# A change to a kernel

A Trainium2 kernel in raw Bass. Each change is traced through the code before it is run; then its result is given, and at the end why.

## The inputs

From the reference program:

~~~python
D_MODEL = 1024
BATCH = 1
SEQ = 256
DEPTH = 1
N_MEM = 256
D_MIX = D_MODEL
DN_HEADS = 4
DN_HEAD_DIM = 128
DN_WIDTH = DN_HEADS * DN_HEAD_DIM
CONV_WIDTH = 4
CHUNK = 64
S5_WIDTH = D_MIX - DN_WIDTH
S5_CH_PER_GROUP = 16
S5_GROUPS = S5_WIDTH // S5_CH_PER_GROUP
S5_STATE = 64
X_HEADS = 4
X_HEAD_DIM = D_MODEL // X_HEADS
D_FF = -(-8 * D_MODEL // (3 * 256)) * 256
EPS = 1e-6
OFF_Q = 0
OFF_K = OFF_Q + DN_WIDTH
OFF_V = OFF_K + DN_WIDTH
OFF_Z = OFF_V + DN_WIDTH
OFF_A = OFF_Z + DN_WIDTH
OFF_B = OFF_A + DN_HEADS
OFF_U = OFF_B + DN_HEADS
D_IN = OFF_U + S5_WIDTH
DEPTH_2 = 2
HEAD_DIM = 64
N_HEADS = D_MODEL // HEAD_DIM
N_SB_HEADS = N_HEADS // 2
N_MOBA_HEADS = N_HEADS - N_SB_HEADS
N_FOX_HEADS = N_HEADS
Q_BLOCK = 128
MOBA_BLOCK = 256
MOBA_TOPK = 3
ROPE_THETA = 10000.0
MEM_LEN = 256
XA_HEADS = 4
XA_HEAD_DIM = 64
XA_DIM = XA_HEADS * XA_HEAD_DIM
D_FF_2 = 2816
CONV_WIDTH_2 = 3
RMS_EPS = 1e-6
NEG_INF = -1e9
N_EVEN = (DEPTH_2 + 1) // 2
N_ODD = DEPTH_2 // 2
def setup_inputs(seed=0):
    out = dict(first_inputs(seed))
    for name, value in second_inputs(seed + 1).items():
        if name != "x":
            out[name + "_2"] = value
    return out
def setup_inputs(seed=0):
    import zlib
    import numpy as np
    out = dict(_drawn_inputs(seed))
    spreads = {}
    factors = {'norm_mix_g': 3.097,
     'dn_norm_g': 4.849,
     's5_a_re': 8.0,
     's5_a_im': 3.014,
     's5_b_re': 4.348,
     's5_b_im': 4.272,
     's5_c_re': 4.276,
     's5_c_im': 4.274,
     's5_log_dt': 3.15,
     's5_b_glu': 8.0,
     'norm_x_g': 8.0,
     'norm_mem_g': 8.0,
     'norm_ffn_g': 3.123,
     'norm_mix_g_2': 3.486,
     'norm_xa_g_2': 8.0,
     'norm_mem_g_2': 8.0,
     'norm_ffn_g_2': 2.951,
     'ffn_conv_b_2': 2.914,
     'final_norm_g_2': 2.791}
    for name, (base, spread) in spreads.items():
        noise = np.random.default_rng([zlib.crc32(name.encode()), seed]).standard_normal(out[name].shape)
        drawn = base * np.exp(spread * noise) if base else spread * noise
        out[name] = __import__('jax').numpy.asarray(drawn.astype(out[name].dtype))
    for name, factor in factors.items():
        out[name] = (out[name] * factor).astype(out[name].dtype)
    return out
~~~

## The kernel

This version passes the check below. Parts that the changes do not touch are left out, as marked.

~~~python
from contextlib import ExitStack
import numpy as np
import concourse.bass as bass
from concourse import mybir
P = 128
T = 256
D = 1024
KD = D // P
TT = T // P
F32, F32R, BF16, I32 = mybir.dt.float32, mybir.dt.float32r, mybir.dt.bfloat16, mybir.dt.int32
ACT = mybir.ActivationFunctionType
ALU = mybir.AluOpType
AX = mybir.AxisListType
EPS = 1e-6
NF = 22
# ... lines 16 to 29 left out
FIRST, _n = {}, 0
for _name, _kind, _k, _m in LINEARS:
    FIRST[_name] = _n
# ... lines 33 to 49 left out
MEM2B_AT = {6 + m: m for m in range(KD)}
# ... lines 51 to 109 left out
    def inc(self, label, *events, by=1):
        sem = self.sem(label)
        self.counts[label] += by
        for e in events:
            assert e not in self.events, e
            self.events[e] = (label, self.counts[label])
        return sem, by
    def at(self, event):
        if self.known is None:
            return self.sem("first_pass"), 1
        label, value = self.known[event]
        return self.sem(label), value
# ... lines 122 to 130 left out
def build(nc, io, known):
    with ExitStack() as ctx:
        sig = Signals(nc, ctx, known)
        inc, at, last = sig.inc, sig.at, sig.last
        def sb(name, shape, dt=F32):
            return ctx.enter_context(nc.sbuf_tensor(name, shape, dt))
        RAW = sb("w_raw", [P, RAW_SLOTS, 1024])
        WHI = sb("w_hi", [P, SPLIT_SLOTS, 1024], F32R)
        WLO = sb("w_lo", [P, SPLIT_SLOTS, 1024], F32R)
        H = sb("h", [P, KD, T])
        AH, AL = sb("a_hi", [P, KD, T], F32R), sb("a_lo", [P, KD, T], F32R)
        BH, BL = sb("b_hi", [P, KD, T], F32R), sb("b_lo", [P, KD, T], F32R)
        K1, V1 = sb("k1", [P, KD, T]), sb("v1", [P, TT, D])
        KM, VM = sb("k_mem2", [P, 2, 2, T]), sb("v_mem2", [P, 2, TT, T])
        PARS, CONS = sb("pars", [P, PAR_COLS]), sb("cons", [P, CON_COLS])
        BFC = sb("bf_consts", [P, 2, P], BF16)
        FOX_SEL = sb("fox_selector", [P, 16], BF16)
# ... lines 148 to 154 stand in the diff
        PS = ctx.enter_context(nc.psum_tensor("banks", [P, 8, 512], F32))
        bank = [PS[:, i, :] for i in range(8)]
# ... lines 157 to 165 left out
        def par(name, i=0, rows=slice(0, P), n=1):
            return PARS[rows, PAR[name] + i:PAR[name] + i + n]
# ... lines 168 to 172 left out
        def sel(h, lo, n, w=P):
# ... lines 174 to 180 left out
        A = (AH, AL)
        B = (BH, BL)
# ... lines 183 to 194 left out
        MEM1, MEM2 = area(12800, KD, T), area(14848, KD, T)
# ... lines 196 to 212 left out
        FS = area(9728, 6, T)
# ... lines 214 to 224 left out
        def _(sp):
            sp.dma_start(PARS[:], io["pars"]).then_inc(*inc("pars_landed", "pars", by=16))
            sp.dma_start(H[:], io["x"]).then_inc(*inc("x_landed", "x", by=16))
            for s in range(SLOTS):
# ... lines 229 to 235 left out
                if s == 5:
                    sp.dma_start(MEM1, io["mem1"]).then_inc(*inc("mem1_landed", "mem1", by=16))
                    sp.dma_start(MEM2, io["mem2"]).then_inc(*inc("mem2_landed", "mem2", by=16))
                if s == FIRST["ffn0"] + 8:
                    sp.wait_ge(*at(("h", "f0", 0)))
# ... lines 241 to 246 left out
            for c in range(2):
                m = slice(c * KD // 2, (c + 1) * KD // 2)
                sp.wait_ge(*at(("out", m.stop - 1)))
                sp.dma_start(io["out"][:, m, :], H[:, m, :]).then_inc(*inc("out_stored", ("stored", c), by=16))
            sp.wait_ge(*at(("stored", 1)))
        @block.tensor
        def _(pe):
# ... lines 254 to 265 left out
            def three(out, w, x, start, stop, weights_move=False, check=False):
                for n, (wi, xi) in enumerate(((0, 0), (0, 1), (1, 0))):
# ... lines 268 to 270 left out
            def blocks(s, b, n=1):
                c = slice(b * P, (b + n) * P)
# ... lines 273 to 279 stand in the diff
                order = [(k + 4) % 8 for k in range(8)] if name == "w_out" else range(K)
                for n, k in enumerate(order):
                    b = m * K + k
                    s = FIRST[name] + b // 8
                    if (m * K + n) % 8 == 0:
                        slot_ready(s)
                    if m == 0:
                        if sums:
                            sums(k)
                        pe.wait_ge(*at(x_ready(k)))
                    ins = three(out, blocks(s, b % 8), pair(x, k), n == 0, n == K - 1)
# ... lines 291 to 296 stand in the diff
                s = FIRST[name] + j
                slot_ready(s)
                for b in range(8 * j // w, 8 * (j + 1) // w):
# ... lines 300 to 302 left out
                    if nh == 0:
                        pe.wait_ge(*at(x_ready(k)))
                    for tt in range(TT):
# ... lines 306 to 308 left out
                        ev = ([("slot", s)] if b * w % 8 + w == 8 and tt == TT - 1 else [])
# ... lines 310 to 312 left out
            def tok(name, x, x_ready):
                for j in range(SHAPE[name][0] * SHAPE[name][1] // 8):
                    tok_slot(name, j, x, x_ready)
            def mean_square(tag, m, out=None):
                pe.wait_ge(*at(("sq", tag, m)))
                ins = mm(bank[2][:, 0:T] if out is None else out, con("ones_d", P), SQ[:, sq_slot(tag, m), :],
                         start=m == 0 and tag != "mem1", stop=m == KD - 1,
                         skip_group_check=tag in ("mem1", "mem2"))
                ins.then_inc(*inc("sums_done", ("sum", tag, m)))
            def rstd_cols(tag, src, b=bank[2]):
                pe.wait_ge(*at(("r", tag)))
# ... lines 324 to 332 stand in the diff
            def s5_turn():
                pe.wait_ge(*at("s5_bb"))
# ... lines 335 to 369 left out
            def delta_l2(i):
                if i == 0:
                    pe.wait_ge(*at(("rc", "mem1")))
# ... lines 373 to 446 left out
            for s, (name, j) in enumerate(STEPS):
                x, ready = {"w_in": (A, "x"), "m_k1": (B, "mem2b"), "m_v1": (B, "mem2b"), "m_k0": (A, "mem2a"),
# ... lines 449 to 525 left out
            def residual(name, x, x_ready):
                for m in range(KD):
                    fm(name, m, x, x_ready)
# ... lines 529 to 568 left out
            def values(tag, h, dims, v, causal, ready, probs):
                pe.wait_ge(*at(ready))
                grp = h // 2 if dims == 64 else h
                if dims == 256 or h % 2 == 0:
                    if grp >= 2:
                        pe.wait_ge(*at(("o_free", tag, grp - 2)))
                    elif tag == "moba":
                        pe.wait_ge(*at(("o_free", "sb", grp + 2)))
                o = bank[6 + grp % 2]
                for dt in range(max(1, dims // P)):
                    for kt in range(TT):
# ... lines 580 to 582 left out
                            o[:, dt * T + lo_t:(dt + 1) * T]
                        ins = mm(out, v[:, kt, c:c + min(dims, P)], probs(h, kt)[:, lo_t:T],
# ... lines 585 to 591 stand in the diff
                s = FIRST[name]
                for f in range(NF + 1):
                    if f < NF:
                        for g in range(2):
                            t = acc_take()
                            out = bank[t % 2][:, 0:T]
# ... lines 598 to 607 stand in the diff
                        pe.wait_ge(*at(("act_lo", tag, f - 1)))
                        for m in range(KD):
                            ins = three(bank[4 + m // 2][:, m % 2 * T:m % 2 * T + T], blocks(s, m),
                                        pair(B, (f - 1) % 3), f == 1 and m % 2 == 0, f == NF, check=True)
                            if f == NF and m % 2 and m < KD - 1:
                                ins.then_inc(*inc("product_done", (name, "bank", m // 2)))
                        ins.then_inc(*inc("product_done", ("slot", s), (name, "down", f - 1),
                                                      *([(name, "bank", 3)] if f == NF else [])))
                        s += 1
            ffn("ffn0", "f0")
            def sums_mx0(k):
                mean_square("fin1", k)
                mean_square("mx0", k, bank[3][:, 0:T])
# ... lines 621 to 637 left out
            for i in range(8 + 3):
                if i < 8:
# ... lines 640 to 648 left out
                    mm(s[:, T:T + P], KF[rows, tile, P:T], QF[rows, tile, P:T], start=False, stop=True,
                       skip_group_check=True).then_inc(*inc("scores_done", ("s", "sb", h)))
                if i >= 3:
                    values("sb", i - 3, 64, VF, True, ("sb_a", i - 3),
# ... lines 653 to 660 left out
                    mm(s[:, T:T + P], con("n_tri", P), M[:, T:T + P], start=False, stop=True,
                       skip_group_check=True).then_inc(*inc("turned_done", ("sb_cum", h)))
# ... lines 663 to 669 stand in the diff
            for name in ("fox_q", "fox_k"):
                for m in range(KD):
                    fm(name, m, A, lambda k: ("a_lo", "mx1", k),
                       (lambda k: mean_square("mx1", k)) if name == "fox_q" else None)
            fm("fox_f", 0, A, lambda k: ("a_lo", "mx1", k))
            rstd_cols("mx1", R)
            tok("fox_v", A, lambda k: ("a_lo", "mx1", k))
# ... lines 677 to 683 stand in the diff
            for m in range(KD):
                mean_square("fin2", m)
        @block.scalar
        def _(act):
            do = nc.scalar.activation
            done = [0]
            def ahead(s):
                while done[0] <= min(s + SPLIT_SLOTS - 1, SLOTS - 1):
                    n = done[0]
                    act.wait_ge(*at(("w_raw", n)))
                    if n >= SPLIT_SLOTS:
                        act.wait_ge(*at(("slot", n - SPLIT_SLOTS)))
                    do(WHI[:, n % SPLIT_SLOTS, :], RAW[:, n % RAW_SLOTS, :], ACT.Copy).then_inc(
# ... lines 697 to 702 left out
            def square(tag, m, src, ready, scale=1.0):
                act.wait_ge(*at(ready))
                if ("sq_used", tag, m) in sq_before:
                    act.wait_ge(*at(sq_before["sq_used", tag, m]))
                dst = SS if m == 0 and tag in SUMMED else SQ[:, sq_slot(tag, m), :]
                do(dst, src, ACT.Square, scale=scale).then_inc(*inc("squares", ("sq", tag, m)))
            def hi(tag, m, x, src, ready, after=None, key="a_hi"):
                act.wait_ge(*at(ready))
# ... lines 711 to 716 stand in the diff
                act.wait_ge(*at(("r_ln", tag)))
                do(dst, dst, ACT.Exp, scale=-0.5).then_inc(*inc("rstd", ("r", tag)))
# ... lines 719 to 721 left out
            def s5_trig():
                act.wait_ge(*at("s5_turns"))
                do(SMALL[:, 96:112], SMALL[:, 80:96], ACT.Abs).then_inc(*inc("s5_act", "s5_abs"))
                do(SMALL[:, 112:128], SMALL[:, 80:96], ACT.Sin, scale=SIN_2PI)
                do(SMALL[:, 144:160], SMALL[:, 80:96], ACT.Sin, scale=SIN_2PI / 2)
                act.wait_ge(*at("s5_abs"))
                do(SMALL[:, 128:144], SMALL[:, 96:112], ACT.Sin, scale=-SIN_2PI, bias=par("half_pi")).then_inc(
# ... lines 729 to 731 left out
            do(SMALL[:, 0:16], par("log_dt", n=16), ACT.Exp).then_inc(*inc("s5_act", "s5_dt"))
            do(SMALL[0:4, 504:505], par("a_log", rows=slice(0, 4)), ACT.Exp).then_inc(*inc("s5_act", "exp_a_log"))
            silu_set()
# ... lines 735 to 741 stand in the diff
            ahead(-1)
            ln_exp()
# ... lines 744 to 747 left out
            do(CIM, CIM, ACT.Copy, scale=-1.0).then_inc(*inc("s5_act", "s5_cneg"))
            def s5_tables(n):
# ... lines 750 to 753 left out
                do(ei_, TR, ACT.Sin, scale=SIN_2PI).then_inc(*inc("s5_act", ("s5_ei", n)))
                do(er_, TR, ACT.Abs).then_inc(*inc("s5_act", ("s5_eabs", n)))
                act.wait_ge(*at(("s5_eabs", n)))
                do(er_, er_, ACT.Sin, scale=-SIN_2PI, bias=half_pi_c).then_inc(*inc("s5_act", ("s5_e", n)))
            def conv_first(c):
                act.wait_ge(*at(("xs", c)))
                do(QKV[:, c, :], XS[:, c % 2, :], ACT.Copy, scale=par("conv_w", 36 + c)).then_inc(
                    *inc("conv_act", ("tap3", c)))
            def conv_silu(c):
                act.wait_ge(*at(("conv", c)))
                do(QKV[:, c, :], QKV[:, c, :], ACT.Silu).then_inc(*inc("conv_act", ("qkv", c)))
            def tok_out(name, nh, dst, i):
                w = min(SHAPE[name][1], 4) * P
                for tt in range(TT):
                    act.wait_ge(*at((name, nh, tt)))
                    freed = [("acc", ACC_OF[name] + 2 * nh + tt)] if nh == 0 or name == "x_v" else []
                    do(dst[:, tt, nh * w:(nh + 1) * w], tok_bank(name, nh, tt)[:, 0:w], ACT.Copy,
                       scale=RC[:, i, tt:tt + 1]).then_inc(*inc("tok_out", (name, "out", nh, tt), *freed))
# ... lines 772 to 786 left out
            def delta_l2_norm(i):
# ... lines 788 to 790 left out
                do(RN, turn[("l2", i)][0].rearrange("p (a b) -> p a b", a=2), ACT.Ln, bias=eps_c, scale=-1.0).then_inc(
                    *inc("delta_act", ("free", ("l2", i))))
                act.wait_ge(*last("delta_act"))
                do(RN, RN, ACT.Exp, scale=-0.5).then_inc(*inc("delta_act", ("rn", i)))
            def delta_gate_rows():
                act.wait_ge(*at("ab"))
                do(SMALL[0:4, 160:416], GATE[0:4, 0, :], ACT.Abs, bias=par("dt_bias", rows=slice(0, 4))).then_inc(
                    *inc("delta_act"))
                act.wait_ge(*last("delta_act"))
                do(SMALL[0:4, 160:416], SMALL[0:4, 160:416], ACT.Exp, scale=-1.0).then_inc(*inc("delta_act"))
# ... lines 801 to 813 left out
            def delta_ys(l):
                for half in range(2):
                    b = turn[("y", l, half)][0].rearrange("p (a b) -> p a b", a=4)
                    act.wait_ge(*at(("y", l, half)))
                    do(YB[:, 4 * half:4 * half + 4, :], b, ACT.Copy).then_inc(
                        *inc("delta_act", ("ys", l, half), ("free", ("y", l, half))))
            def delta_rhs():
                for half in range(2):
# ... lines 822 to 824 left out
                    for i in range(4):
                        h, c = 2 * half + i // 2, i % 2
                        ins = do(RHS[:, 2 * h + c, :], b[:, i * P:(i + 1) * P], ACT.Copy,
                                 scale=SMALL[:, 420 + 8 * c + 4 + h:420 + 8 * c + 5 + h])
                    ins.then_inc(*inc("delta_act", ("rhs", half), ("free", ("vt", half))))
                act.wait_ge(*at("kt"))
                for h in range(4):
                    ins = do(KDEC[:, h, :], turn["kt"][0][:, h * P:(h + 1) * P], ACT.Copy,
                             scale=SMALL[:, 436 + h:437 + h])
                ins.then_inc(*inc("delta_act", "kdec", ("free", "kt")))
            for s, (name, j) in enumerate(STEPS):
# ... lines 836 to 842 left out
                if s in MEM_SUMS_AT:
                    m = MEM_SUMS_AT[s]
                    square("mem2", m, MEM2[:, m, :], "mem2")
# ... lines 846 to 861 stand in the diff
                if s == 25:
                    act.wait_ge(*at("ab"))
# ... lines 864 to 872 left out
                if name in ("m_v0", "m_v1") and j == 1:
                    act.wait_ge(*at(("rc", "mem2")))
                    tok_out(name, 0, VM[:, int(name[3]), :, :], 2)
                if name == "x_v" and j % 4 == 3:
                    act.wait_ge(*at(("rc", "mem1")))
# ... lines 878 to 890 left out
            def glu_out(m):
# ... lines 892 to 894 left out
                do(SG[:, m, :], bank[t % 2][:, 0:T], ACT.Sigmoid,
                   bias=par("b_glu", m)).then_inc(*inc("delta_act", ("sg", m), ("acc", t)))
            def delta_on(i):
# ... lines 898 to 903 left out
                do(ORN[:, i % 2, :], ORN[:, i % 2, :], ACT.Exp, scale=-0.5).then_inc(*inc("delta_act", ("orn", i)))
            glu_out(0)
            act.wait_ge(*at("s1"))
            do(S1, turn["s1"][0].rearrange("p (a b) -> p a b", a=4), ACT.Copy).then_inc(
                *inc("delta_act", "s1s", ("free", "s1")))
            glu_out(1)
            for c in range(2):
# ... lines 911 to 913 left out
                do(OT[:, :, c * P:(c + 1) * P], turn[("o", c)][0].rearrange("p (a b) -> p a b", a=4),
                   ACT.Copy).then_inc(*inc("delta_act", ("ot", c), ("free", ("o", c))))
# ... lines 916 to 924 left out
            delta_on(3)
            for m in range(4):
# ... lines 927 to 938 stand in the diff
            def plain(name, K=8):
                for s in range(FIRST[name], FIRST[name] + K * SHAPE[name][1] // 8):
                    ahead(s)
            def attention(tag, heads, dims, causal, out0=0):
                ln_exp()
                for i in range(heads + 4):
# ... lines 945 to 957 left out
                    if 2 <= i < heads + 2:
# ... lines 959 to 963 left out
                        if causal:
                            do(PROBT[:, h % 2, 0, :], b[:, 0:T], ACT.Copy)
                            ins = do(PROBT[:, h % 2, 1, P:T], b[:, T + P:2 * T], ACT.Copy)
                        else:
                            ins = do(PROBT[:, h % 2, :, :], b[:, :].rearrange("p (a b) -> p a b", a=2), ACT.Copy)
                        ins.then_inc(*inc("probs_turned", ("pt", tag, h)))
            def values_hi(tag, h, dims, out0):
# ... lines 971 to 974 left out
                n = max(1, dims // P)
# ... lines 976 to 986 stand in the diff
                    if f < NF:
                        for g in range(2):
                            ahead(s)
                            s += 1
                            if conv is not None:
                                act.wait_ge(*at(("fs", tag, f, g)))
                                if f >= 2:
                                    act.wait_ge(*at(("fa", tag, f - 2)))
                                do(FC[:, 2 * (f % 2) + g, :], FS[:, 2 * (f % 3) + g, :], ACT.Identity,
                                   scale=par(f"cw{conv}", 88 + g * NF + f), bias=par(f"cb{conv}", g * NF + f)).then_inc(
                                    *inc("ffn_conv_first", ("fc", tag, f, g)))
                        buf = FS[:, 2 * (f % 3), :] if conv is None else FC[:, 2 * (f % 2), :]
                        act.wait_ge(*at(("fs", tag, f, 0) if conv is None else ("fcv", tag, f, 0)))
                        do(buf, buf, ACT.Silu).then_inc(*inc("ffn_silu", ("silu", tag, f)))
                    if f:
                        ahead(s)
                        s += 1
                    if f < NF:
                        act.wait_ge(*at(("fa", tag, f)))
                        if f >= 3:
# ... lines 1007 to 1023 stand in the diff
            do(MR2, MR2, ACT.Exp, scale=-0.5).then_inc(*inc("rstd", "mx0_second"))
            ahead(FIRST["ab_q"] + 1)
# ... lines 1026 to 1029 left out
            do(COS, COS, ACT.Sin, scale=-1.0, bias=half_pi_c).then_inc(*inc("rope_act", "cos"))
            plain("ab_q")
            plain("ab_k")
            tok_all("ab_v", VF, "mx0", 0)
            ln_exp()
            for i in range(8 + 4):
# ... lines 1036 to 1039 left out
                if i < 8:
                    h = i
                    act.wait_ge(*at(("s", "sb", h)))
                    if h >= 3:
                        act.wait_ge(*at(("o", "sb", h - 3)))
# ... lines 1045 to 1047 left out
                    do(a, a, ACT.Exp, scale=-1.0).then_inc(*inc("sb_act"))
                    act.wait_ge(*last("sb_act"))
                    do(a, a, ACT.Ln, bias=one_c).then_inc(*inc("sb_act", ("sb_ln", h)))
# ... lines 1051 to 1061 stand in the diff
            for s in range(2):
                ahead(FIRST["fox_v"] + s)
# ... lines 1064 to 1066 left out
            do(CK[0:96, :], CK[0:96, :], ACT.Exp, scale=-1.0).then_inc(*inc("rope_act"))
            act.wait_ge(*last("rope_act"))
# ... lines 1069 to 1079 stand in the diff
            done = [0]
            def ahead(s):
                while done[0] <= min(s + SPLIT_SLOTS - 1, SLOTS - 1):
                    n = done[0]
                    if not lo_on_pool(n):
                        dve.wait_ge(*at(("w_hi", n)))
                        v.tensor_tensor(WLO[:, n % SPLIT_SLOTS, :], RAW[:, n % RAW_SLOTS, :],
                                        WHI[:, n % SPLIT_SLOTS, :].bitcast(F32), ALU.subtract).then_inc(
                            *inc("w_lo_made", ("w_lo", n)))
                    done[0] += 1
# ... lines 1090 to 1102 stand in the diff
                    *inc("input_lo", (key[1], tag, m)))
            def acc_bank(t):
# ... lines 1105 to 1107 left out
            a_re, a_im = par("a_re", n=16), par("a_im", n=16)
            v.tensor_tensor(den, a_re, a_re, ALU.mult)
            step(v.tensor_tensor(SMALL[:, 208:224], a_im, a_im, ALU.mult))
# ... lines 1111 to 1122 stand in the diff
            def s5_channel_major():
                dve.wait_ge(*at("s5_turned"))
# ... lines 1125 to 1127 left out
            def s5_arg(n):
# ... lines 1129 to 1133 left out
                step(v.tensor_scalar(TI, TI, ROUND, None, ALU.subtract), label="s5_vec")
# ... lines 1135 to 1161 left out
            def conv(c):
                dve.wait_ge(*at(("tap3", c)))
                for j in (1, 2, 3):
# ... lines 1165 to 1168 left out
                    else:
                        ins.then_inc(*inc("conv_vec", ("conv", c)))
            dve.wait_ge(*at(("r", "x")))
            def w_in_out(m):
                dve.wait_ge(*at(("w_in", m)))
# ... lines 1174 to 1180 left out
                if 6 <= m < 16:
                    dve.wait_ge(*at(("conv", m - 6)))
# ... lines 1183 to 1192 left out
            def scaled(name, m, dst, r, scale=1.0):
                t = ACC_OF[name] + m
                dve.wait_ge(*at((name, m)))
                v.scalar_tensor_tensor(dst, acc_bank(t), scale, r, ALU.mult, ALU.mult).then_inc(
# ... lines 1197 to 1221 left out
            def delta_cols():
# ... lines 1223 to 1227 left out
                for half in range(2):
# ... lines 1229 to 1235 left out
                    v.tensor_tensor(SMALL[:, 436 + 2 * half:438 + 2 * half], g_last, COL[:, 2 * half:2 * half + 2],
                                    ALU.subtract).then_inc(*inc("delta_vec", ("dt_arg", half)))
# ... lines 1238 to 1268 left out
            def delta_first():
                for half in range(2):
                    hs = slice(4 * half, 4 * half + 4)
                    dve.wait_ge(*at(("bk", 0, half)))
                    v.tensor_tensor(XT[:, hs, :], id4, DT[:, hs, :], ALU.subtract).then_inc(
                        *inc("delta_vec", ("xt", 0, half)))
                    dve.wait_ge(*at(("y", 0, half)))
                    v.tensor_tensor(X[:, hs, :], id4, four(("y", 0, half)), ALU.subtract).then_inc(
                        *inc("delta_vec", ("x", 1, half), ("free", ("y", 0, half))))
            def delta_x(l):
                for half in range(2):
                    hs = slice(4 * half, 4 * half + 4)
                    dve.wait_ge(*at(("p1", l, half)))
                    if l < 6:
                        dve.wait_ge(*at(("p2", l, half)))
                        v.tensor_tensor(X[:, hs, :], X[:, hs, :], four(("p2", l, half)), ALU.subtract).then_inc(
# ... lines 1285 to 1309 stand in the diff
                    s5_arg(ARG_AT[s])
# ... lines 1311 to 1314 left out
                if name == "w_in":
# ... lines 1316 to 1390 left out
            def residual(name, tag, g):
                K, M = SHAPE[name]
                for m in range(KD):
                    ahead(FIRST[name] + (m * K + K - 1) // 8)
                    t = ACC_OF[name] + m
# ... lines 1396 to 1407 stand in the diff
                        h = i
                        o = 448 + 8 * (h % 2)
# ... lines 1410 to 1431 left out
            def values_lo(tag, h, dims, out0):
# ... lines 1433 to 1438 left out
                src = bank[6 + grp % 2][:, 0:n * T].rearrange("p (a b) -> p a b", a=n)
                v.tensor_tensor(BL[:, s, :], src, BH[:, s, :].bitcast(F32), ALU.subtract).then_inc(
# ... lines 1441 to 1451 left out
            def ffn(name, tag, tag_next, g_next, conv=None):
# ... lines 1453 to 1456 left out
                for f in range(NF + 1):
                    if f < NF:
# ... lines 1459 to 1483 left out
                        src = (FS[:, 2 * (f % 3), :], FS[:, 2 * (f % 3) + 1, :]) if conv is None else \
                            (FC[:, 2 * (f % 2), :], FC[:, 2 * (f % 2) + 1, :])
                        v.tensor_tensor(FA[:, f % 2, :], src[0], src[1], ALU.mult).then_inc(
# ... lines 1487 to 1490 left out
                    if f < NF:
                        dve.wait_ge(*at(("act_hi", tag, f)))
                        v.tensor_tensor(BL[:, f % 3, :], FA[:, f % 2, :], BH[:, f % 3, :].bitcast(F32),
                                        ALU.subtract).then_inc(*inc("ffn_act_lo", ("act_lo", tag, f)))
                for m in range(KD):
                    if m % 2 == 0:
# ... lines 1497 to 1508 stand in the diff
            step(v.tensor_tensor(MR2, MR1, bank[3][:, 0:T], ALU.mult))
            step(v.tensor_tensor(MR2, MR2, MR1, ALU.mult), "mx0_arg")
            ahead(FIRST["ab_q"])
# ... lines 1512 to 1515 left out
            step(v.tensor_scalar(RT, RT, ROUND, None, ALU.subtract))
# ... lines 1517 to 1520 left out
            v.tensor_tensor(R, MR1, MR2, ALU.mult).then_inc(*inc("vector_step", ("r", "mx0")))
# ... lines 1522 to 1528 left out
            dve.wait_ge(*at(("r", "mx0")))
# ... lines 1530 to 1597 left out
            dve.wait_ge(*at(("r", "fin2")))
            for m in range(KD):
                v.scalar_tensor_tensor(H[:, m, :], H[:, m, :], par("g2_fin", m), R[:], ALU.mult, ALU.mult).then_inc(
                    *inc("h_made", ("out", m)))
        @block.gpsimd
        def _(pool):
# ... lines 1604 to 1662 left out
            def lo_part(n):
                if lo_on_pool(n):
                    pool.wait_ge(*at(("w_hi", n)))
                    g.tensor_tensor(WLO[:, n % SPLIT_SLOTS, :], RAW[:, n % RAW_SLOTS, :],
                                    WHI[:, n % SPLIT_SLOTS, :].bitcast(F32), ALU.subtract).then_inc(
# ... lines 1668 to 1715 left out
def attention_inputs(tag):
# ... lines 1717 to 1721 left out
    if tag == "sb":
# ... lines 1723 to 1729 left out
for _name, _kind, _k, _m in LINEARS:
    ACC_OF[_name] = _n
    _n += 4 if _name == "x_v" else 2 if _kind == "tok" else 2 * NF if _kind == "ffn" else _m
# ... lines 1733 to 1739 stand in the diff
_reader = {}
for _t, _m in _seq:
    _sum = ("sum", _t, KD - 1 if _t in SUMMED else _m)
    if (_t, _m) == ("xa", 0):
        _reader.update({0: ("on", 2), 1: ("on", 3)})
    _buf = "summed" if _t in SUMMED and _m == 0 else sq_slot(_t, _m)
# ... lines 1746 to 1756 stand in the diff
def tok_blocks(w):
    k, m = w.shape
# ... lines 1759 to 1770 left out
def kernel(**inputs):
# ... lines 1772 to 1774 left out
    w_in = a["w_in"][0]
# ... lines 1776 to 1846 left out
~~~

## The check

Each version is built for the chip and then run in the instruction-level simulator with its race detector on. The run must end, and the outputs must be finite and agree with the reference within bounds. A version can fail by a data race, a semaphore race, a deadlock, NaN or inf, wrong values, a read of memory that it has not written, or a refusal by the build. The simulator fills memory that was never written with NaN and refuses most reads of bytes that still belong to an earlier tile.

## Change 1, to the kernel above

~~~diff
--- before.py
+++ after.py
@@ -148,7 +148,6 @@
         R, MR1, MR2 = (sb(n, [P, T])[:] for n in ("rstd", "mem_rstd1", "mem_rstd2"))
         RC = sb("rstd_cols", [P, 3, TT])
         SQ = sb("squares", [P, 2, T])
-        HG = sb("gained", [P, 2, T])
         SMALL = sb("small", [P, 512])
         ARENA_COLS = 18944
         ARENA = sb("arena", [P, ARENA_COLS])
@@ -273,7 +272,7 @@
                 return WHI[:, s % SPLIT_SLOTS, c], WLO[:, s % SPLIT_SLOTS, c]
             def pair(x, k, cols=slice(0, T)):
                 return x[0][:, k, cols], x[1][:, k, cols]
-            def fm(name, m, x, x_ready, sums=None):
+            def fm(name, m, x, x_ready, sums=None, whole_sum=None):
                 K = SHAPE[name][0]
                 t = acc_take()
                 out = bank[t % 2][:, 0:T]
@@ -291,6 +290,8 @@
                     ev = ([("slot", s)] if (m * K + n) % 8 == 7 else []) + ([(name, m)] if n == K - 1 else [])
                     if ev:
                         ins.then_inc(*inc("product_done", *ev))
+                if m == 0 and whole_sum:
+                    whole_mean_square(whole_sum)
             def tok_slot(name, j, x, x_ready):
                 K, M = SHAPE[name]
                 w = min(M, 4)
@@ -324,9 +325,7 @@
                 for tt in range(TT):
                     ins = tp(b[:, T + 32 * tt:T + 32 * tt + 32], src[0:32, tt * P:tt * P + P], ident[0:32, 0:32])
                 ins.then_inc(*inc("sums_done", ("rc_ps", tag)))
-            def whole_mean_square(tag, k):
-                if k < KD - 1:
-                    return
+            def whole_mean_square(tag):
                 pe.wait_ge(*at(("ssq", tag, KD - 1)))
                 mm(bank[2][:, 0:T], con("ones_d", P), SS, start=True, stop=True).then_inc(
                     *inc("sums_done", ("sum", tag, KD - 1)))
@@ -585,7 +584,7 @@
                                  start=kt == 0, stop=kt == TT - 1)
                 ins.then_inc(*inc("values_done", ("o", tag, h)))
             for m in range(KD):
-                fm("x_q", m, A, lambda k: ("a_lo", "xa", k), lambda k: whole_mean_square("xa", k))
+                fm("x_q", m, A, lambda k: ("a_lo", "xa", k), whole_sum="xa")
             attention("xa", 4, 256, QF, K1, V1, False)
             residual("x_o", B, lambda k: ("att_in", "xa", k))
             def ffn(name, tag):
@@ -598,10 +597,11 @@
                             slot_ready(s)
                             for k in range(KD):
                                 if f == 0 and g == 0:
-                                    whole_mean_square(tag, k)
                                     pe.wait_ge(*at(("a_lo", tag, k)))
                                 ins = three(out, blocks(s, k), pair(A, k), k == 0, k == KD - 1)
                             ins.then_inc(*inc("product_done", ("slot", s), (name, f, g)))
+                            if f == 0 and g == 0:
+                                whole_mean_square(tag)
                             s += 1
                     if f:
                         slot_ready(s)
@@ -663,7 +663,7 @@
             attention("moba", 8, 64, QF[:, 4:8, :], KF[:, 4:8, :], VF[:, :, 512:1024], True)
             residual("ab_o", B, lambda k: ("att_in", "sb" if k < 4 else "moba", k % 4))
             for m in range(2):
-                fm("m_q0", m, A, lambda k: ("a_lo", "xa0", k), lambda k: whole_mean_square("xa0", k))
+                fm("m_q0", m, A, lambda k: ("a_lo", "xa0", k), whole_sum="xa0")
             attention("xa0", 4, 64, QF, KM[:, 0, :, :], VM[:, 0, :, :], False)
             residual("m_o0", B, lambda k: ("att_in", "xa0", k))
             ffn("ffn1", "f1")
@@ -677,7 +677,7 @@
             attention("fox", 16, 64, QF, KF, VF, True, bias=True)
             residual("fox_o", B, lambda k: ("att_in", "fox", k))
             for m in range(2):
-                fm("m_q1", m, A, lambda k: ("a_lo", "xa1", k), lambda k: whole_mean_square("xa1", k))
+                fm("m_q1", m, A, lambda k: ("a_lo", "xa1", k), whole_sum="xa1")
             attention("xa1", 4, 64, QF, KM[:, 1, :, :], VM[:, 1, :, :], False)
             residual("m_o1", B, lambda k: ("att_in", "xa1", k))
             ffn("ffn2", "f2")
@@ -711,6 +711,11 @@
                 if after:
                     act.wait_ge(*at(after))
                 do(x[0][:, m, :], src, ACT.Copy).then_inc(*inc("input_hi", (key, tag, m)))
+            def hi_gained(tag, m, x, src, g, ready, after=None):
+                act.wait_ge(*at(ready))
+                if after:
+                    act.wait_ge(*at(after))
+                do(x[0][:, m, :], src, ACT.Copy, scale=par(g, m)).then_inc(*inc("input_hi", ("a_hi", tag, m)))
             def rstd(tag, dst, src=None, scale=1.0, rows=slice(0, P)):
                 act.wait_ge(*at(("sum", tag, KD - 1)))
                 do(dst, bank[2][:, 0:T] if src is None else src, ACT.Ln, bias=eps_c).then_inc(*inc("rstd", ("r_ln", tag)))
@@ -735,7 +740,7 @@
             s5_trig()
             for m in range(KD):
                 square("x", m, H[:, m, :], "x")
-                hi("x", m, A, HG[:, m % 2, :], ("hg", "x", m))
+                hi_gained("x", m, A, H[:, m, :], "g_mix", "x")
                 if m == 1:
                     ahead(-2)
                     act.wait_ge(*at("cons"))
@@ -846,16 +851,16 @@
                     square("mem1", m, MEM1[:, m, :], "mem1")
                 if s in MEM2B_AT:
                     m = MEM2B_AT[s]
-                    hi("mem2b", m, B, HG[:, m % 2, :], ("hg", "mem2b", m))
+                    hi_gained("mem2b", m, B, MEM2[:, m, :], "g2_mem1", "mem2")
                 if s == 15:
                     ln_exp()
                     rstd("mem2", MR2, bank[5][:, 0:T])
                     rstd("mem1", MR1, bank[5][:, T:2 * T])
                     silu_set()
                 for m in MEM2A_AT.get(s, ()):
-                    hi("mem2a", m, A, HG[:, m % 2, :], ("hg", "mem2a", m), after=("slot", FIRST["w_in"] + 20))
+                    hi_gained("mem2a", m, A, MEM2[:, m, :], "g2_mem0", "mem2", after=("slot", FIRST["w_in"] + 20))
                 for m in MEM1_AT.get(s, ()):
-                    hi("mem1", m, B, HG[:, m % 2, :], ("hg", "mem1", m), after=("slot", FIRST["m_v1"] + 1))
+                    hi_gained("mem1", m, B, MEM1[:, m, :], "g_mem", "mem1", after=("slot", FIRST["m_v1"] + 1))
                 if s == 21:
                     act.wait_ge(*at(("z", 3)))
                     do(Z, Z, ACT.Silu).then_inc(*inc("conv_act", "silu_z"))
@@ -927,12 +932,12 @@
                 hi("mix", 4 + m, B, YS[:, m, :], ("y_g", m), after=("slot", FIRST["x_k"] + 7), key="mix_hi")
             for m in range(4):
                 hi("mix", m, B, OT[:, m, :], ("o_n2", m), key="mix_hi")
-            def residual(name, tag):
+            def residual(name, tag, g):
                 K, M = SHAPE[name]
                 for m in range(KD):
                     ahead(FIRST[name] + (m * K + K - 1) // 8)
+                    hi_gained(tag, m, A, H[:, m, :], g, ("h", tag, m))
                     square(tag, m, H[:, m, :], ("h", tag, m))
-                    hi(tag, m, A, HG[:, m % 2, :], ("hg", tag, m))
                 ahead(FIRST[name] + K * M // 8)
                 ln_exp()
                 rstd(tag, R)
@@ -976,11 +981,11 @@
                 src = bank[6 + grp % 2][:, 0:n * T].rearrange("p (a b) -> p a b", a=n)
                 do(BH[:, out0 + grp * n:out0 + (grp + 1) * n, :], src, ACT.Copy).then_inc(
                     *inc("values_hi", ("o_hi", tag, grp)))
-            residual("w_out", "xa")
+            residual("w_out", "xa", "g_x")
             plain("x_q")
             attention("xa", 4, 256, False)
-            residual("x_o", "f0")
-            def ffn(name, tag, tag_next, conv=None):
+            residual("x_o", "f0", "g_ffn")
+            def ffn(name, tag, tag_next, g_next, conv=None):
                 silu_set()
                 s = FIRST[name]
                 for f in range(NF + 1):
@@ -1007,17 +1012,17 @@
                             act.wait_ge(*at((name, "down", f - 3)))
                         do(BH[:, f % 3, :], FA[:, f % 2, :], ACT.Copy).then_inc(*inc("ffn_act_hi", ("act_hi", tag, f)))
                 for m in range(KD):
+                    if g_next:
+                        hi_gained(tag_next, m, A, H[:, m, :], g_next, ("h", tag_next, m))
                     if tag_next == "mx0":
                         square("fin1", m, H[:, m, :], ("h", tag_next, m))
                         square("mx0", m, H[:, m, :], ("h", tag_next, m), par("g_fin", m))
                     else:
                         square(tag_next, m, H[:, m, :], ("h", tag_next, m))
-                    if tag_next != "fin2":
-                        hi(tag_next, m, A, HG[:, m % 2, :], ("hg", tag_next, m))
                 ahead(s)
                 ln_exp()
                 rstd("fin1" if tag_next == "mx0" else tag_next, MR1 if tag_next == "mx0" else R)
-            ffn("ffn0", "f0", "mx0")
+            ffn("ffn0", "f0", "mx0", "g_both")
             act.wait_ge(*at("mx0_arg"))
             do(MR2, MR2, ACT.Ln, bias=eps_c).then_inc(*inc("rstd", "mx0_ln"))
             act.wait_ge(*at("mx0_ln"))
@@ -1051,11 +1056,11 @@
                 if i >= 4:
                     values_hi("sb", i - 4, 64, 0)
             attention("moba", 8, 64, True, 4)
-            residual("ab_o", "xa0")
+            residual("ab_o", "xa0", "g2_xa0")
             plain("m_q0")
             attention("xa0", 4, 64, False)
-            residual("m_o0", "f1")
-            ffn("ffn1", "f1", "mx1", conv=0)
+            residual("m_o0", "f1", "g2_ffn0")
+            ffn("ffn1", "f1", "mx1", "g2_mix1", conv=0)
             plain("fox_q")
             plain("fox_k")
             plain("fox_f")
@@ -1069,11 +1074,11 @@
             do(CK[0:96, :], CK[0:96, :], ACT.Ln, bias=one_c[0:96, :]).then_inc(*inc("rope_act", "fox_ln"))
             tok_all("fox_v", VF, "mx1", 0)
             attention("fox", 16, 64, True)
-            residual("fox_o", "xa1")
+            residual("fox_o", "xa1", "g2_xa1")
             plain("m_q1")
             attention("xa1", 4, 64, False)
-            residual("m_o1", "f2")
-            ffn("ffn2", "f2", "fin2", conv=1)
+            residual("m_o1", "f2", "g2_ffn1")
+            ffn("ffn2", "f2", "fin2", None, conv=1)
         @block.vector
         def _(dve):
             v = nc.vector
@@ -1090,13 +1095,10 @@
             def step(ins, *events, label="vector_step"):
                 ins.then_inc(*inc(label, *events))
                 dve.wait_ge(*last(label))
-            def gain(tag, m, src, g, ready=None):
-                if ready:
-                    dve.wait_ge(*at(ready))
-                if ("hg_used", tag, m) in hg_before:
-                    dve.wait_ge(*at(hg_before["hg_used", tag, m]))
-                v.tensor_scalar(HG[:, m % 2, :], src, par(g, m), None, ALU.mult).then_inc(
-                    *inc("gained", ("hg", tag, m)))
+            def lo_gained(tag, m, x, src, g):
+                dve.wait_ge(*at(("a_hi", tag, m)))
+                v.scalar_tensor_tensor(x[1][:, m, :], src, par(g, m), x[0][:, m, :].bitcast(F32),
+                                       ALU.mult, ALU.subtract).then_inc(*inc("input_lo", ("a_lo", tag, m)))
             def lo(tag, m, x, src, key=("a_hi", "a_lo")):
                 dve.wait_ge(*at((key[0], tag, m)))
                 v.tensor_tensor(x[1][:, m, :], src, x[0][:, m, :].bitcast(F32), ALU.subtract).then_inc(
@@ -1111,12 +1113,9 @@
             step(v.tensor_tensor(den, den, SMALL[:, 208:224], ALU.add))
             v.reciprocal(den, den).then_inc(*inc("vector_step", "s5_den"))
             v.tensor_tensor(par("g_both", n=8), par("g_fin", n=8), par("g2_mix0", n=8), ALU.mult)
-            for m in range(KD + 1):
-                if m < KD:
-                    gain("x", m, H[:, m, :], "g_mix", "x")
-                if m:
-                    lo("x", m - 1, A, HG[:, (m - 1) % 2, :])
-                if m == 2:
+            for m in range(KD):
+                lo_gained("x", m, A, H[:, m, :], "g_mix")
+                if m == 1:
                     ahead(-2)
             ahead(0)
             turns, mag = SMALL[:, 80:96], SMALL[:, 240:256]
@@ -1285,25 +1284,14 @@
                             *inc("delta_vec", ("x", l + 1, half), ("free", ("p2", l, half))))
                     v.tensor_tensor(XT[:, hs, :], XT[:, hs, :], four(("p1", l, half)), ALU.subtract).then_inc(
                         *inc("delta_vec", ("xt", l, half), ("free", ("p1", l, half))))
-            def input_part(tag, m, x, src, g):
-                if m < KD:
-                    gain(tag, m, src[:, m, :], g, tag[0:4])
-                if m:
-                    lo(tag, m - 1, x, HG[:, (m - 1) % 2, :])
             for s, (name, j) in enumerate(STEPS):
                 ahead(s)
                 if s in MEM2B_AT:
-                    input_part("mem2b", MEM2B_AT[s], B, MEM2, "g2_mem1")
-                if s - 1 in MEM2B_AT and MEM2B_AT[s - 1] == KD - 1:
-                    input_part("mem2b", KD, B, MEM2, "g2_mem1")
+                    lo_gained("mem2b", MEM2B_AT[s], B, MEM2[:, MEM2B_AT[s], :], "g2_mem1")
                 for m in MEM2A_AT.get(s, ()):
-                    input_part("mem2a", m, A, MEM2, "g2_mem0")
-                    if m == KD - 1:
-                        input_part("mem2a", KD, A, MEM2, "g2_mem0")
+                    lo_gained("mem2a", m, A, MEM2[:, m, :], "g2_mem0")
                 for m in MEM1_AT.get(s, ()):
-                    input_part("mem1", m, B, MEM1, "g_mem")
-                    if m == KD - 1:
-                        input_part("mem1", KD, B, MEM1, "g_mem")
+                    lo_gained("mem1", m, B, MEM1[:, m, :], "g_mem")
                 if 6 <= s < 18:
                     conv(s - 6)
                 if s in ARG_AT:
@@ -1396,12 +1384,11 @@
                     dve.wait_ge(*at((name, m)))
                     step(v.tensor_tensor(H[:, m, :], H[:, m, :], acc_bank(t), ALU.add),
                          ("h", tag, m), ("acc", t), label="h_made")
-                    gain(tag, m, H[:, m, :], g)
                     if m:
+                        lo_gained(tag, m - 1, A, H[:, m - 1, :], g)
                         square_sum(tag, m - 1)
-                        lo(tag, m - 1, A, HG[:, (m - 1) % 2, :])
+                lo_gained(tag, KD - 1, A, H[:, KD - 1, :], g)
                 square_sum(tag, KD - 1)
-                lo(tag, KD - 1, A, HG[:, (KD - 1) % 2, :])
             def attention(tag, heads, dims, causal, out0=0):
                 for i in range(heads + 5):
                     if i < heads:
@@ -1497,12 +1484,10 @@
                         dve.wait_ge(*at((name, "bank", m // 2)))
                     step(v.tensor_tensor(H[:, m, :], H[:, m, :], bank[4 + m // 2][:, m % 2 * T:m % 2 * T + T], ALU.add),
                          ("h", tag_next, m), label="h_made")
-                    if g_next:
-                        gain(tag_next, m, H[:, m, :], g_next)
-                        if m:
-                            lo(tag_next, m - 1, A, HG[:, (m - 1) % 2, :])
+                    if g_next and m:
+                        lo_gained(tag_next, m - 1, A, H[:, m - 1, :], g_next)
                 if g_next:
-                    lo(tag_next, KD - 1, A, HG[:, (KD - 1) % 2, :])
+                    lo_gained(tag_next, KD - 1, A, H[:, KD - 1, :], g_next)
             ffn("ffn0", "f0", "mx0", "g_both")
             dve.wait_ge(*at(("r", "fin1")))
             dve.wait_ge(*at(("sum", "mx0", KD - 1)))
@@ -1733,7 +1718,7 @@
 def sq_slot(tag, m):
     return {"mem2": 0, "mem1": 1, "fin1": 0, "mx0": 1}.get(tag, m % 2)
 SUMMED = ("xa", "f0", "xa0", "f1", "xa1", "f2")
-sq_before, hg_before = {}, {}
+sq_before = {}
 _seq = [("x", m) for m in range(KD)] + [(t, m) for m in range(KD) for t in ("mem2", "mem1")]
 for _tag in ("xa", "f0", "mx0", "xa0", "f1", "mx1", "xa1", "f2", "fin2"):
     _seq += [(t, m) for m in range(KD) for t in (("fin1", "mx0") if _tag == "mx0" else (_tag,))]
@@ -1746,11 +1731,6 @@
     if _buf in _reader:
         sq_before["sq_used", _t, _m] = _reader[_buf]
     _reader[_buf] = _sum if _t not in SUMMED or _m == 0 else ("ssq", _t, _m)
-_tags = ["x", "mem2b", "mem2a", "mem1", "xa", "f0", "mx0", "xa0", "f1", "mx1", "xa1", "f2"]
-_seq = [(t, m) for t in _tags for m in range(KD)]
-for _i, (_t, _m) in enumerate(_seq):
-    if _i >= 2:
-        hg_before["hg_used", _t, _m] = ("a_lo", *_seq[_i - 2])
 def fm_blocks(w):
     k, m = w.shape
     return w.reshape(k // P, P, m // P, P).transpose(2, 0, 1, 3).reshape(-1, P, P)
~~~

### Trace

1. The diff, in order.
 - The SBUF buffer `HG` [P, 2, T] goes, which frees 2 KiB per partition.
 - PE: `fm` gains `whole_sum`. `whole_mean_square(tag)` loses its `k` guard and is issued after the m == 0 group. In `ffn` it comes after the f = 0, g = 0 group. It touches bank 2, SS and `sums_done`.
 - ACT: new `hi_gained` computes AH or BH = Copy(src * gain) straight from H, MEM1 or MEM2. It is used for x, mem2b, mem2a, mem1, every residual and two ffn tails with `g2_mix1` and `g_both`. fin2 gets None.
 - ACT order within a residual or ffn tail: hi now precedes the square.
 - DVE: `gain` and `input_part` go. `lo_gained` = src * gain - hi, one `scalar_tensor_tensor` into AL or BL.
 - DVE x loop: KD trips, with `ahead(-2)` at m == 1 instead of m == 2.
 - DVE residual: lo of m-1 now precedes `square_sum` of m-1.
 - Module level: `hg_before` and its builder go.

2. Operand legality. `hi_gained` uses `ACT.Copy` with a [P, 1] `scale`. `conv_first` does the same with `scale=par("conv_w", 36 + c)`, and the Trainium skill's ScalarE page gives ACTIVATE a scale that may be a per-partition pointer. `lo_gained` on VectorE takes two SBUF tensors, both starting at partition 0, and one pointer scalar. All are 256 columns in SBUF, and hi is read as `bitcast(F32)`. Both instructions are legal.

3. Numbers. Before: HG = fl(src*g), hi = round(HG), lo = HG - hi. Now ACT forms src*g in fp32 and writes it as F32R. DVE forms the product again and subtracts that hi. Whatever rounding hi got, lo takes up the remainder, so hi + lo is still src*g to about the same precision. Gain names pair up: x has `g_mix` on both engines, mem2b `g2_mem1`, mem2a `g2_mem0`, mem1 `g_mem`, and mx0 `g_both`. For the residuals and ffn1 the printed ACT calls pass g_x, g_ffn, g2_xa0, g2_ffn0, g2_mix1, g2_xa1 and g2_ffn1. The DVE calls lie mostly in lines left out, but DVE's `residual(name, tag, g)` already took its gain, and those calls are unchanged.

4. Does ACT read `g_both` before it is written? DVE writes it with `v.tensor_tensor(par("g_both", n=8), ...)`, which has no increment. ACT's first read is `hi_gained("mx0", 0, ...)`, after the wait on `("h", "mx0", 0)`. That is a VectorE increment many instructions later on a queue that the Trainium skill's TensorE page calls strict FIFO. Strict FIFO alone is an order of issue. However, between the write and that event DVE passes many waits on its own later instructions: each `step` increments and then waits, and the page on VectorE says one intervening DVE op or a semaphore removes the same-engine hazard. The write is complete well before. The same chain covers DVE's read in `lo_gained`. Closed.

5. Other new reads of PARS and inputs. ACT read `par("log_dt")` before the x loop, and `pars` lands in one DMA, so `g_mix` is there. DVE dropped its waits on "x", "mem1" and "mem2". In each case it now waits for `("a_hi", tag, m)`, which ACT increments only after `act.wait_ge(*at(ready))` with ready "x", "mem2" or "mem1". The DMA is therefore ordered before DVE's read through ACT.

6. The x loop, by hand.
 - ACT m=0: square into SQ 0, hi 0. m=1: square into SQ 1, hi 1, then `ahead(-2)` and the wait on cons. m=2: the square waits for `("sum", "x", 0)`.
 - PE: `slot_ready(0)` needs w_lo 0, then sums(0).
 - Is w_lo 0 made without ACT's m=2? DVE m=0: waits hi 0, lo 0. m=1: waits hi 1, lo 1, `ahead(-2)`, which waits for w_hi from ACT's `ahead(-2)` in its m=1 trip. Nothing there needs sum 0.
 - PE then runs sum 0 and the k=0 products. ACT m=2 proceeds, and DVE m=2 waits for hi 2.
 - Last trip: square 7 waits sum 5. PE reaches it after a_lo 4, which DVE has made. No cycle.

7. STEPS loop, mem2b, steps 6 to 13. DVE formerly waited at step s for hi of m-1, from ACT's step s-1. Now it waits at step s for hi of m, before `conv(s - 6)` and before `w_in_out`. Does ACT need anything from DVE's step s before its own hi? Printed before hi: the mem squares, whose buffers are freed by PE sums of m-1. If the PE sum sits behind the w_in group of step s-1, that group needs accumulator s-3, freed by DVE in step s-3 by the order of `w_in_out`. ACT lines 836 to 842 are left out. If they hold the conv calls, DVE's `conv(s-6)` needs tap3 of s-6. An ACT call for channel s-5 would need xs from DVE step s-1, which is satisfied. A call for channel s-4 placed ahead of hi would close a cycle. No printed line shows that placement, so the point stays a residual risk.

8. mem2a and mem1. hi waits for slot w_in+20 or m_v1+1. PE finishes slot 20 with accumulator 18 freed by an earlier DVE step. In the old code DVE already waited for hi 7 in the same step (the `m == KD - 1` branch), and for each earlier m of a tuple. DVE writes AL or BL only after a_hi, so the slot wait covers lo too. MEM1 and MEM2 are now read by ACT in hi and by DVE in lo. PE products on these inputs follow a_lo, so whatever is ordered after the products is safe. The lines that place later tensors on that arena range, and some of their writers, are left out.

9. Residual, by hand. DVE m=0: H[0] updated, event h 0. m=1: h 1, wait hi 0, lo 0, `square_sum` 0. ACT m=0: hi 0 after h 0, then square 0 into SS. m=1: hi 1, square 1. ACT m=3: square 3 reuses SQ 1 and waits ssq 1, issued by DVE in its m=2 trip after hi 1. DVE m=4 waits hi 3, which precedes square 3. Last: lo 7 after hi 7, then `square_sum` 7 after square 7. No cycle. May AH[m] be overwritten while PE reads it? h m waits `(name, m)`, a product after every earlier use of A, and TensorE matmuls complete in program order.

10. ffn tail. For mx0, ACT does hi m, then fin1 and mx0 squares, each waiting for sum m-1. PE's `sums_mx0(k)` needs those squares for k, then a_lo k. DVE gives a_lo m-1 after h m and a_hi m-1; it has no wait on sums itself, and through ACT's squares of m-2 it needs only sums up to m-3. H is rewritten only behind `("r", "mx0")`, which follows the squares, and ACT's hi reads are earlier than those. fin2 has no gain on either engine, so no a_hi is expected.

11. `whole_mean_square` now follows the m=0 group. The rstd wait on `("sum", tag, 7)` is met by an instruction that needs only ssq 7. Could PE block first? The m=0 group needs a_lo 7, made before ssq 7 on DVE without r. Accumulator m=2 (or f=1) needs DVE, which needs r, but the sum is already issued by then. With M = 2 (`m_q0`) the sum sits between m=0 and m=1. The open group of bank t%2 is closed before bank 2 starts. Bank 2's previous user is as far behind as before, since the matmul only moved later. SS is guarded by `sq_before` on `("sum", tag, 7)`.

12. ACT's `ahead` before rstd waits at most for the preceding linear's last slot, which PE finishes before the new linear's sum. Event names stay unique: `("a_hi", tag, m)` and `("a_lo", tag, m)` are each made once. `input_hi` is raised by ACT alone and `input_lo` by DVE alone, so no wait can be met by another engine's increment.

13. Weighing. No fault is found in the printed lines. The riskiest new access is ACT's read of `g_both`, closed by the wait on `("h", "mx0", m)` behind DVE's own waits. The chief open risk is a cycle at steps 6 to 13 through ACT lines left out. Next is an arena writer guarded too early. The forecast is that the version passes.

Verdict before the run: it passes the check (chance of passing: 85 in 100).

### Result

The version passed the check. It also gave the right result on a Trainium2 chip.

## Why change 1 passed

A near version deadlocked:

~~~text
DeadlockException: Deadlock detected!
simulate(): machine quiescent with 28 timeline(s) still parked — deadlock:
  core 0 I-11164: parked on SemWait { wait: SyncWait { sync_type: semaphore, id: 123, ant_name: Some("sums_done"), wait_mode: sem_ge_imm, wait_value: Some(1), wait_reg: None }, receive_overhead_ns: 8 }
  core 0 I-14046: parked on SemWait { wait: SyncWait { sync_type: semaphore, id: 153, ant_name: Some("input_hi"), wait_mode: sem_ge_imm, wait_value: Some(3), wait_reg: None }, receive_overhead_ns: 7 }
[cut]
~~~

From that version to this one:

~~~diff
--- before.py
+++ after.py
@@ -1116,5 +1116,5 @@
             for m in range(KD):
                 lo_gained("x", m, A, H[:, m, :], "g_mix")
-                if m == 2:
+                if m == 1:
                     ahead(-2)
             ahead(0)
~~~

The start of the x loop is where this could most easily break. ACT's third `square` reuses `SQ` slot 0, so it first waits for `("sum", "x", 0)`, the first `sums_done` increment. PE forms that sum in `fm` only after `slot_ready(s)`, which needs the split weights. DVE supplies its share of `WLO` in `ahead(-2)`.

The new `lo_gained` waits for the hi part of its own m. The line `if m == 1:` puts `ahead(-2)` after the waits for hi 0 and hi 1 only, and ACT makes both without any sum.

In the near version `ahead(-2)` follows `lo_gained("x", 2, ...)`. DVE waits there for `input_hi` 3, which ACT raises only after `square("x", 2, ...)`. That square waits for `sums_done` 1, and PE lacks its weights. The message shows waits at exactly `sums_done` 1 and `input_hi` 3. They are likely ACT's and DVE's, since the message names no engines; PE's wait is not in the uncut part.

The earlier kernel also had `if m == 2:`, but there `lo("x", m - 1, ...)` lagged one trip, so no hi later than hi 1 was awaited before `ahead(-2)`. The deciding rule comes from the code: an instruction that others need must not follow a wait that depends on them in the same in-order program.

The trace in hindsight. The forecast was right. Step 6 decided it: it ran ACT, PE and DVE through the first x trips and noted that nothing before DVE's `ahead(-2)` needs sum 0, the point the near version breaks. Step 7's doubt about a cycle through the unprinted ACT lines, and step 8's about later arena writers, rested on left-out lines. The pass settles both for the simulator, and the correct chip result agrees. Step 7's account of when `w_in` accumulators are freed, and step 10's claim about when `H` is rewritten, also leaned on lines not printed.

To carry over. When a delayed consumer is changed to wait for the current trip's product, recheck every call placed by trip number in that loop: here the weight split had to move one trip earlier, because the third square waits for a sum that needs those weights.
